# A change to a kernel

A Trainium2 kernel in Tile. Each change is traced through the code before it is run; then its result is given, and at the end why.

## The inputs

From the reference program:

~~~python
D_MODEL = 2048
BATCH = 1
SEQ = 256
DEPTH = 1
CHUNK = 64
Q_BLOCK = 128
EPS = 1e-6
MIX_WIDTH = D_MODEL
N_GROUPS = 4
GROUP_WIDTH = MIX_WIDTH // N_GROUPS
CONV_WIDTH = 3
POOL_WINDOWS = (2, 4, 8, 16)
POOL_GROUP_DIM = GROUP_WIDTH // len(POOL_WINDOWS)
GLA_HEADS = 4
GLA_VALUE_DIM = GROUP_WIDTH // GLA_HEADS
GLA_KEY_DIM = GLA_VALUE_DIM // 2
GLA_RANK = 16
GLA_TAU = 16.0
FOX_HEADS = 4
FOX_HEAD_DIM = GROUP_WIDTH // FOX_HEADS
FOX_GATE_BIAS = 3.0
D_FF = -(-8 * D_MODEL // (3 * 256)) * 256
IN_SPLITS = (
    GROUP_WIDTH, GROUP_WIDTH, GROUP_WIDTH,
    GROUP_WIDTH,
    GLA_HEADS * GLA_KEY_DIM, GLA_HEADS * GLA_KEY_DIM, GROUP_WIDTH, GROUP_WIDTH, GLA_RANK,
    GROUP_WIDTH, GROUP_WIDTH, GROUP_WIDTH, FOX_HEADS,
)
IN_COLS = sum(IN_SPLITS)
kernel_name = 'hybrid_conv_pool_gla_fox_trunk'
_first_inputs = setup_inputs
_narrow_inputs = setup_inputs
~~~

The reference program's inputs, by name, type and shape:

~~~text
x: float32 [1, 256, 2048]
norm_mix_g: float32 [1, 2048]
w_in: float32 [1, 2048, 5140]
conv_w: float32 [1, 3, 1, 512]
pool_w: float32 [1, 4, 128, 128]
pool_scale: float32 [1, 512]
gla_w_decay: float32 [1, 16, 256]
gla_b_decay: float32 [1, 256]
gla_out_g: float32 [1, 128]
fox_q_g: float32 [1, 128]
fox_k_g: float32 [1, 128]
fox_b_f: float32 [1, 4]
w_out: float32 [1, 2048, 2048]
norm_ffn_g: float32 [1, 2048]
w_gate: float32 [1, 2048, 5632]
w_up: float32 [1, 2048, 5632]
w_down: float32 [1, 5632, 2048]
~~~

## The kernel

This version passes the check below.

~~~python
from contextlib import ExitStack
import numpy as np
import concourse.bass as bass
import concourse.tile as tile
from concourse import mybir
from concourse._compat import with_exitstack
F32 = mybir.dt.float32
BF16 = mybir.dt.bfloat16
F32R = mybir.dt.float32r
U8 = mybir.dt.uint8
AF = mybir.ActivationFunctionType
ALU = mybir.AluOpType
AX = mybir.AxisListType
P = 128
T = 256
D = 2048
KT = D // P
FF = 5632
FT = FF // P
EPS = 1e-6
LOOK = 3
AHEAD = 200
WARM = 10
LEVELS = (32, 16, 8, 4, 2, 1)
CB, CC, CH, PU = 0, 512, 1024, 1536
GQ, GK, GV, GG, GA = 2048, 2304, 2560, 3072, 3584
FQ, FK, FV, FGATE = 3600, 4112, 4624, 5136
P_G1, P_G2, P_CONV, P_PSC, P_BDEC, P_OUTG, P_FQG, P_FKG, P_BF = 0, 16, 32, 44, 48, 50, 51, 52, 53
NPAR = 54
C_ID, C_ONE, C_CAUS, C_RST, C_CNT, NCON = 0, 128, 384, 640, 896, 960
def shape_constants():
    c = np.zeros((P, NCON), np.float32)
    i = np.arange(P)
    s, t = i[:, None], i[None, :]
    c[:, C_ID:C_ID + P] = s == t
    c[:, C_ONE:C_ONE + T] = 1.0
    c[:, C_CAUS + P:C_CAUS + T] = np.where(t <= s, 0.0, -1e30)
    c[:, C_RST:C_RST + T] = (np.arange(T) % 64) != 0
    for g in range(4):
        n = 2 << g
        c[:, C_CNT + 16 * g:C_CNT + 16 * (g + 1)] = np.float32(1.0) / np.minimum(np.arange(16) + 1, n).astype(np.float32)
    m = [(s // (2 * h) == t // (2 * h)) & (s // h != t // h) for h in LEVELS]
    m.append((s < 64) & (t >= 64))
    return c, np.stack(m, axis=1).astype(np.float32)
@with_exitstack
def trunk_kernel(ctx: ExitStack, tc: tile.TileContext, a, out):
    nc = tc.nc
    V, S, PE = nc.vector, nc.scalar, nc.tensor
    keep = ctx.enter_context(tc.tile_pool(name="keep", bufs=1))
    wpool = ctx.enter_context(tc.tile_pool(name="wpool", bufs=4))
    ev = ctx.enter_context(tc.tile_pool(name="ev", bufs=2))
    psA = ctx.enter_context(tc.tile_pool(name="psA", bufs=6, space=bass.MemoryType.PSUM))
    psM = ctx.enter_context(tc.tile_pool(name="psM", bufs=2, space=bass.MemoryType.PSUM))
    def acc():
        return psA.tile([P, 512], F32, name="acc")
    def misc():
        return psM.tile([P, 512], F32, name="misc")
    xT = keep.tile([P, KT, T], F32, name="xT")
    par = keep.tile([P, NPAR], F32, name="par")
    con = keep.tile([P, NCON], F32, name="con")
    u = keep.tile([P, KT, 2, T], F32R, name="u")
    rb = keep.tile([P, T], F32, name="rb")
    rcol = keep.tile([P, 2], F32, name="rcol")
    mixer = ExitStack()
    mx = mixer.enter_context(tc.tile_pool(name="mx", bufs=1))
    k4 = mixer.enter_context(tc.tile_pool(name="k4", bufs=7))
    k2 = mixer.enter_context(tc.tile_pool(name="k2", bufs=2))
    msk = mx.tile([P, 7, P], U8, name="msk")
    wdec = mx.tile([16, T], F32, name="wdec")
    poolw = mx.tile([P, 4, P], F32, name="poolw")
    y = mx.tile([P, KT, 2, T], F32R, name="y")
    wsm = y[:, 0:4].rearrange("p a b t -> p (a b t)").rearrange("p (k c) -> p k c", k=KT)
    wsm_raw = k2.tile([P, KT, 20], F32, name="wsm_raw", tag="ar", bufs=2)
    ident = con[:, C_ID:C_ID + P]
    ones = con[:, C_ONE:C_ONE + P]
    staged = {}
    issued = [0]
    total = a["wall"].shape[0]
    def stage_through(n, ahead=AHEAD, parts=1):
        while issued[0] <= min(n, total - 1):
            i = issued[0]
            raw = wpool.tile([P, 1024], F32, name="raw", bufs=3)
            hi = wpool.tile([P, 1024], F32R, name="hi")
            lo = wpool.tile([P, 1024], F32R, name="lo")
            with tc.high_priority(offset=ahead):
                for q in range(parts):
                    c = slice(q * 1024 // parts, (q + 1) * 1024 // parts)
                    nc.sync.dma_start(out=raw[:, c], in_=a["wall"][i][:, c])
                    S.copy(out=hi[:, c], in_=raw[:, c])
                    V.tensor_tensor(out=lo[:, c], in0=raw[:, c], in1=hi[:, c].bitcast(F32), op=ALU.subtract)
            staged[i] = (hi, lo)
            issued[0] += 1
    tasks = []
    used = [0]
    def side(n):
        while n > 0 and tasks:
            try:
                next(tasks[0])
                n -= 1
            except StopIteration:
                tasks.pop(0)
    def next_chunk():
        i = used[0]
        used[0] += 1
        stage_through(i + LOOK)
        return staged.pop(i)
    def block_fm(rhs, order, steps=0, tail=False):
        b = [acc(), acc()]
        n = len(order)
        for c0 in range(0, n, 4):
            hi, lo = next_chunk()
            hi = hi.rearrange("p (k c) -> p k c", k=4)
            lo = lo.rearrange("p (k c) -> p k c", k=4)
            for kk in range(4):
                k = order[c0 + kk]
                first, last = c0 + kk == 0, c0 + kk == n - 1
                if tail:
                    continue
                for m in range(2):
                    cs = slice(m * P, (m + 1) * P)
                    def whole():
                        PE.matmul(b[m], lhsT=hi[:, kk, cs], rhs=rhs[:, k], start=first, stop=last)
                    def rest():
                        PE.matmul(b[m][:, T:], lhsT=lo[:, kk, cs], rhs=rhs[:, k, 0], start=False, stop=False,
                                  skip_group_check=True)
                    for f in (whole, rest) if first else (rest, whole):
                        f()
            if tail:
                turns = [(kk, m) for kk in range(4) for m in range(2)]
                if c0 + 4 == n:
                    turns = [(kk, m) for m in range(2) for kk in range(4)]
                for kk, m in turns:
                    k = order[c0 + kk]
                    cs = slice(m * P, (m + 1) * P)
                    o = b[m][:, :T]
                    PE.matmul(o, lhsT=hi[:, kk, cs], rhs=rhs[:, k, 0], start=c0 + kk == 0, stop=False)
                    PE.matmul(o, lhsT=hi[:, kk, cs], rhs=rhs[:, k, 1], start=False, stop=False)
                    PE.matmul(o, lhsT=lo[:, kk, cs], rhs=rhs[:, k, 0], start=False, stop=c0 + kk == n - 1)
            side(steps)
        return b
    def block_lead():
        b = [acc(), acc()]
        for k0 in range(0, KT, 2):
            if k0 % 4 == 0:
                hi, lo = [v.rearrange("p (k c) -> p k c", k=4) for v in next_chunk()]
            def whole():
                for k in (k0, k0 + 1):
                    for m in range(2):
                        PE.matmul(b[m], lhsT=hi[:, k % 4, m * P:(m + 1) * P], rhs=u[:, k], start=k == 0,
                                  stop=k == KT - 1)
            def rest():
                for k in (k0, k0 + 1):
                    for m in range(2):
                        PE.matmul(b[m][:, T:], lhsT=lo[:, k % 4, m * P:(m + 1) * P], rhs=u[:, k, 0], start=False,
                                  stop=False, skip_group_check=True)
            end = k0 + 2 == KT
            for f in (rest, whole) if end else (whole, rest):
                f()
        return b
    def block_tm(steps=0):
        b = [acc(), acc()]
        for c0 in range(0, KT, 2):
            hi, lo = next_chunk()
            hi = hi.rearrange("p (k c) -> p k c", k=2)
            lo = lo.rearrange("p (k c) -> p k c", k=2)
            for kk in range(2):
                k = c0 + kk
                for t in range(2):
                    ts = slice(t * P, (t + 1) * P)
                    PE.matmul(b[t], lhsT=u[:, k, 0, ts], rhs=hi[:, kk], start=k == 0, stop=False)
                    PE.matmul(b[t], lhsT=u[:, k, 1, ts], rhs=hi[:, kk], start=False, stop=False)
                    PE.matmul(b[t], lhsT=u[:, k, 0, ts], rhs=lo[:, kk], start=False, stop=k == KT - 1)
            side(steps)
        return b
    def halves(bank):
        t1 = ev.tile([P, T], F32, name="t1")
        S.copy(out=t1, in_=bank[:, T:])
        t2 = ev.tile([P, T], F32, name="t2")
        V.tensor_tensor(out=t2, in0=bank[:, :T], in1=t1, op=ALU.add)
        return t2
    def split_into(dst, src):
        S.copy(out=dst[:, 0], in_=src)
        V.tensor_tensor(out=dst[:, 1], in0=src, in1=dst[:, 0].bitcast(F32), op=ALU.subtract)
    def split_scaled(dst, src, scale):
        S.activation(out=dst[:, 0], in_=src, func=AF.Copy, scale=scale)
        V.scalar_tensor_tensor(out=dst[:, 1], in0=src, scalar=scale, in1=dst[:, 0].bitcast(F32),
                               op0=ALU.mult, op1=ALU.subtract)
    def rsqrt_of(dst, src, pool, mul, n):
        v = pool.tile([P, n], F32, name=f"rs_v{n}")
        V.tensor_scalar(out=v, in0=src, scalar1=mul, scalar2=EPS, op0=ALU.mult, op1=ALU.add)
        r = pool.tile([P, n], F32, name=f"rs_r{n}")
        S.activation(out=r, in_=v, func=AF.Sqrt)
        V.reciprocal(out=r, in_=r)
        q = pool.tile([P, n], F32, name=f"rs_q{n}")
        V.tensor_tensor(out=q, in0=r, in1=r, op=ALU.mult)
        V.tensor_tensor(out=q, in0=q, in1=v, op=ALU.mult)
        V.tensor_scalar(out=q, in0=q, scalar1=-0.5, scalar2=1.5, op0=ALU.mult, op1=ALU.add)
        V.tensor_tensor(out=dst, in0=r, in1=q, op=ALU.mult)
    def token_rstd(sq):
        ps = misc()
        for t in range(2):
            PE.matmul(ps[:, t:t + 1], lhsT=sq[:, t * P:(t + 1) * P], rhs=con[:, C_ONE:C_ONE + 1], start=True, stop=True)
        rsqrt_of(rcol, ps[:, 0:2], ev, 1.0 / D, 2)
        yield
        yield
        ps2 = misc()
        for t in range(2):
            dg = ev.tile([P, P], F32, name="dg")
            V.tensor_scalar(out=dg, in0=ident, scalar1=rcol[:, t:t + 1], scalar2=None, op0=ALU.mult)
            PE.matmul(ps2[:, t * P:(t + 1) * P], lhsT=ones, rhs=dg, start=True, stop=True)
        S.copy(out=rb, in_=ps2[:, :T])
        yield
    first = tc.high_priority(offset=1000)
    first.__enter__()
    idle = k2.tile([P, 512], BF16, name="idle", tag="ee", bufs=1)
    V.memset(idle, 0.0)
    S.copy(out=rcol, in_=idle[:, 0:2])
    warm = misc()
    for i in range(WARM):
        PE.matmul(warm, lhsT=idle[:, 0:P], rhs=idle, start=True, stop=True)
    def split_u(k):
        g = par[:, P_G1 + k:P_G1 + k + 1]
        S.activation(out=u[:, k, 0], in_=xT[:, k], func=AF.Copy, scale=g)
        V.scalar_tensor_tensor(out=u[:, k, 1], in0=xT[:, k], scalar=g, in1=u[:, k, 0].bitcast(F32),
                               op0=ALU.mult, op1=ALU.subtract)
    nc.scalar.dma_start(out=par, in_=a["par"])
    V.memset(wsm.bitcast(F32), 0.0)
    for j in range(4):
        for h in (0, 2):
            ks = slice(4 * j + h, 4 * j + h + 2)
            nc.sync.dma_start(out=xT[:, ks], in_=a["xT"][:, ks])
            if h == 0:
                stage_through(j, 0, 2)
            split_u(4 * j + h)
            split_u(4 * j + h + 1)
    nc.sync.dma_start(out=wsm_raw, in_=a["wsm"])
    first.__exit__(None, None, None)
    nc.sync.dma_start(out=con, in_=a["con"])
    nc.sync.dma_start(out=wdec, in_=a["wdec"])
    msk_raw = k4.tile([P, 7, P], F32, name="msk_raw", tag="k4")
    nc.sync.dma_start(out=msk_raw, in_=a["msk"])
    nc.sync.dma_start(out=poolw, in_=a["poolw"])
    sq = mx.tile([P, T], F32, name="sq")
    bs = acc()
    def first_norm():
        for j in range(4):
            part = k4.tile([P, 4, T], F32, name="sqp", tag="k4")
            S.activation(out=part, in_=xT[:, 4 * j:4 * j + 4], func=AF.Square)
            if j == 0:
                total_sq = part
            else:
                V.tensor_tensor(out=total_sq, in0=total_sq, in1=part, op=ALU.add)
            yield
        half = total_sq[:, 0:2]
        V.tensor_tensor(out=half, in0=half, in1=total_sq[:, 2:4], op=ALU.add)
        V.tensor_tensor(out=sq, in0=half[:, 0], in1=half[:, 1], op=ALU.add)
    def split_small():
        for c, w, s0 in ((0, 16, 0), (32, 4, 16)):
            S.copy(out=wsm[:, :, c:c + w], in_=wsm_raw[:, :, s0:s0 + w])
            V.tensor_tensor(out=wsm[:, :, 64 + c:64 + c + w], in0=wsm_raw[:, :, s0:s0 + w],
                            in1=wsm[:, :, c:c + w].bitcast(F32), op=ALU.subtract)
    def log_sigmoid(m, e, part, shape):
        S.activation(out=e, in_=e, func=AF.Exp, scale=-1.0)
        yield
        z = k2.tile(shape, F32, name="lsz", tag="qe", bufs=2)[part]
        V.tensor_scalar(out=z, in0=e, scalar1=2.0, scalar2=None, op0=ALU.add)
        w = k2.tile(shape, F32, name="lsw", tag="ke", bufs=2)[part]
        V.reciprocal(out=w, in_=z)
        yield
        yield
        yield
        yield
        V.tensor_tensor(out=z, in0=e, in1=w, op=ALU.mult)
        V.tensor_tensor(out=w, in0=z, in1=z, op=ALU.mult)
        yield
        V.tensor_scalar(out=e, in0=w, scalar1=1.0 / 13, scalar2=None, op0=ALU.mult)
        for c in (11, 9, 7, 5, 3):
            V.scalar_tensor_tensor(out=e, in0=e, scalar=1.0 / c, in1=w, op0=ALU.add, op1=ALU.mult)
            yield
        V.scalar_tensor_tensor(out=e, in0=e, scalar=1.0, in1=z, op0=ALU.add, op1=ALU.mult)
        V.scalar_tensor_tensor(out=m, in0=e, scalar=-2.0, in1=m, op0=ALU.mult, op1=ALU.add)
        yield
    gqT = k2.tile([P, 2, T], F32, name="gqT", bufs=1)
    gkT = k2.tile([P, 2, T], F32, name="gkT", bufs=1)
    cum = k2.tile([P, 2, T], F32, name="cum", bufs=1)
    pt = [k2.tile([P, 4, P], F32, name=f"pt{i}", bufs=1) for i in range(3)]
    fcum = mx.tile([36, T], F32, name="fcum")
    fmin = mx.tile([36, T], F32, name="fmin")
    fe = mx.tile([36, T], F32, name="fe")
    fhl = [mx.tile([36, T], F32R, name=f"fhl{i}") for i in range(2)]
    sel = mx.tile([36, 512], F32R, name="sel")
    fcol = mx.tile([P, 2, 4], F32, name="fcol")
    fsel = slice(32, 36)
    def gates():
        t1 = k2.tile([36, 512], F32, name="sm1", tag="qe", bufs=2)
        S.copy(out=t1, in_=bs[64:100])
        t2 = k2.tile([36, 512], F32, name="sm2", tag="ke", bufs=2)
        V.tensor_tensor(out=t2, in0=bs[0:36], in1=t1, op=ALU.add)
        z = k2.tile([36, T], F32, name="smz", tag="qe", bufs=2)
        V.tensor_tensor(out=z, in0=t2[:, :T], in1=t2[:, T:], op=ALU.add)
        V.tensor_tensor(out=z, in0=z, in1=rb[0:36], op=ALU.mult)
        yield
        fs = slice(32, 36)
        bf = par[fs, P_BF:P_BF + 1]
        V.tensor_scalar(out=fmin[fs], in0=z[fs], scalar1=bf, scalar2=0.0, op0=ALU.add, op1=ALU.min)
        S.activation(out=fe[fs], in_=z[fs], func=AF.Abs, bias=bf)
        ps = misc()
        for f in range(2):
            PE.matmul(ps[:, f * T:(f + 1) * T], lhsT=wdec[:, f * P:(f + 1) * P], rhs=z[0:16], start=True, stop=True)
        m = k2.tile([P, 2, T], F32, name="gm", tag="ar", bufs=2)
        e = k2.tile([P, 2, T], F32, name="ge", tag="ee", bufs=1)
        for f in range(2):
            bd = par[:, P_BDEC + f:P_BDEC + f + 1]
            pf = ps[:, f * T:(f + 1) * T]
            V.tensor_scalar(out=m[:, f], in0=pf, scalar1=bd, scalar2=0.0, op0=ALU.add, op1=ALU.min)
            S.activation(out=e[:, f], in_=pf, func=AF.Abs, bias=bd)
        yield
        yield from log_sigmoid(m, e, slice(0, P), [P, 2, T])
        for f in range(2):
            V.tensor_tensor_scan(out=cum[:, f], data0=con[:, C_RST:C_RST + T], data1=m[:, f], initial=0.0,
                                 op0=ALU.mult, op1=ALU.add)
        yield
    def forget():
        fs = slice(32, 36)
        yield from log_sigmoid(fmin[fs], fe[fs], fs, [36, T])
        V.tensor_tensor_scan(out=fcum[fs], data0=con[fs, C_ONE:C_ONE + T], data1=fmin[fs], initial=0.0,
                             op0=ALU.mult, op1=ALU.add)
        V.tensor_scalar(out=sel[fs].rearrange("p (h q) -> p h q", h=4),
                        in0=ident[fs, 32:36, None].broadcast_to([4, 4, P]), scalar1=-1.0, scalar2=None, op0=ALU.mult)
        V.tensor_copy(out=fhl[0][fs], in_=fcum[fs])
        V.tensor_tensor(out=fhl[1][fs], in0=fcum[fs], in1=fhl[0][fs].bitcast(F32), op=ALU.subtract)
        yield
        yield
        ps = misc()
        for t in range(2):
            PE.transpose(out=ps[:, t * 4:t * 4 + 4], in_=fcum[fs, t * P:(t + 1) * P], identity=ident[fs, 32:36])
        V.tensor_copy(out=fcol.rearrange("p t h -> p (t h)"), in_=ps[:, 0:8])
        yield
    def scores(qe, ke, pairs):
        banks = [misc(), misc()]
        for n, (st, tt) in enumerate(pairs):
            for h in range(4):
                b = slice(64 * (h % 2), 64 * (h % 2) + 64)
                c = 2 * n + h // 2
                PE.matmul(banks[h % 2][:, c * P:(c + 1) * P], lhsT=ke[b, h // 2, st * P:(st + 1) * P],
                          rhs=qe[b, h // 2, tt * P:(tt + 1) * P], start=True, stop=True)
        return [x[:, :2 * len(pairs) * P].rearrange("p (c t) -> p c t", t=P) for x in banks]
    def gla():
        V.tensor_copy(out=msk, in_=msk_raw)
        a64 = None
        args = [(gqT, gkT)]
        for li in range(9):
            if li < 8:
                ar = k2.tile([P, 2, T], F32, name="ar", bufs=2)
                if li < 6:
                    h = LEVELS[li]
                    cv = cum.rearrange("p f (n two h) -> p (f n) two h", two=2, h=h)
                    av = ar.rearrange("p f (n two h) -> p (f n) two h", two=2, h=h)
                    ref = cv[:, :, 0, h - 1:h].broadcast_to([P, T // h, h])
                    V.tensor_tensor(out=av[:, :, 0], in0=ref, in1=cv[:, :, 0], op=ALU.subtract)
                    V.tensor_tensor(out=av[:, :, 1], in0=cv[:, :, 1], in1=ref, op=ALU.subtract)
                else:
                    cv = cum.rearrange("p f (c t) -> p f c t", c=4)
                    av = ar.rearrange("p f (c t) -> p f c t", c=4)
                    def last(c):
                        return cv[:, :, c, 63:64].broadcast_to([P, 2, 64])
                    if li == 6:
                        for c in (0, 2):
                            V.tensor_tensor(out=av[:, :, c], in0=last(c), in1=cv[:, :, c], op=ALU.subtract)
                            V.tensor_copy(out=av[:, :, c + 1], in_=cv[:, :, c + 1])
                        a64 = av
                    else:
                        V.tensor_tensor(out=av[:, :, 0], in0=a64[:, :, 0], in1=last(1), op=ALU.add)
                        V.tensor_tensor(out=av[:, :, 1], in0=last(1), in1=cv[:, :, 1], op=ALU.subtract)
                        V.tensor_copy(out=av[:, :, 2], in_=cv[:, :, 2])
                        V.tensor_tensor(out=av[:, :, 3], in0=cv[:, :, 3], in1=last(2), op=ALU.add)
                yield
                ee = k2.tile([P, 2, T], F32, name="ee", bufs=1)
                S.activation(out=ee, in_=ar, func=AF.Exp, scale=1.0 / 16)
                qe = k2.tile([P, 2, T], F32, name="qe", bufs=2)
                V.tensor_tensor(out=qe, in0=gqT, in1=ee, op=ALU.mult)
                yield
                ke = k2.tile([P, 2, T], F32, name="ke", bufs=2)
                V.tensor_tensor(out=ke, in0=gkT, in1=ee, op=ALU.mult)
                args.append((qe, ke))
                yield
            if li == 1:
                yield
                yield
            qa, ka = args.pop(0)
            if li < 8:
                for ps, dst in zip(scores(qa, ka, ((0, 0), (1, 1))), pt):
                    if li == 0:
                        V.tensor_tensor(out=dst, in0=ps, in1=ident[:, None, :].broadcast_to([P, 4, P]), op=ALU.mult)
                    else:
                        V.copy_predicated(out=dst, mask=msk[:, li - 1][:, None, :].broadcast_to([P, 4, P]), data=ps)
                    yield
            else:
                for ps, e in zip(scores(qa, ka, ((0, 1),)), range(2)):
                    S.copy(out=pt[2][:, 2 * e:2 * e + 2], in_=ps)
                yield
    def head_rstd(dst, src, n):
        s2 = k2.tile([P, n, P], F32, name="hsq", tag="ar", bufs=2)
        S.activation(out=s2, in_=src, func=AF.Square)
        V.tensor_reduce(out=dst, in_=s2, axis=AX.X, op=ALU.add)
    def gla_out(gv, sgg):
        ob = k4.tile([P, 2, 4, P], F32, name="ob", tag="k4")
        ss = mx.tile([P, 8], F32, name="gss")
        for t in range(2):
            ps = misc()
            for h in range(4):
                o = ps[:, h * P:(h + 1) * P]
                vs = slice(h * P, (h + 1) * P)
                if t == 0:
                    PE.matmul(o, lhsT=pt[h % 2][:, h // 2], rhs=gv[:, 0, vs], start=True, stop=True)
                else:
                    PE.matmul(o, lhsT=pt[2][:, 2 * (h % 2) + h // 2], rhs=gv[:, 0, vs], start=True, stop=False)
                    PE.matmul(o, lhsT=pt[h % 2][:, 2 + h // 2], rhs=gv[:, 1, vs], start=False, stop=True)
            S.copy(out=ob[:, t], in_=ps.rearrange("p (h v) -> p h v", h=4))
            head_rstd(ss[:, 4 * t:4 * t + 4], ob[:, t], 4)
            yield
        rs = mx.tile([P, 8], F32, name="grs")
        rsqrt_of(rs, ss, mx, 1.0 / P, 8)
        yield
        obv = ob.rearrange("p t h v -> p (t h) v")
        V.tensor_tensor(out=sgg, in0=sgg, in1=obv, op=ALU.mult)
        yield
        V.tensor_tensor(out=obv, in0=sgg, in1=rs[:, :, None].broadcast_to([P, 8, P]), op=ALU.mult)
        yield
        yield
        yield
        yield
        og = par[:, P_OUTG:P_OUTG + 1]
        for h in range(4):
            ps = misc()
            for t in range(2):
                PE.transpose(out=ps[:, t * P:(t + 1) * P], in_=ob[:, t, h], identity=ident)
            split_scaled(y[:, 8 + h], ps[:, :T], og)
            yield
    def fox_qk(qk, qkT):
        ss = mx.tile([P, 16], F32, name="fss")
        for i in range(4):
            head_rstd(ss[:, 4 * i:4 * i + 4], qk[i // 2][:, i % 2].rearrange("p (h d) -> p h d", h=4), 4)
            yield
        rs = mx.tile([P, 16], F32, name="frs")
        rsqrt_of(rs, ss, mx, 1.0 / P, 16)
        yield
        for i in range(2):
            qn = k4.tile([P, 8, P], F32, name="qn", tag="k4")
            V.tensor_tensor(out=qn, in0=qk[i].rearrange("p t (h d) -> p (t h) d", h=4),
                            in1=rs[:, 8 * i:8 * i + 8, None].broadcast_to([P, 8, P]), op=ALU.mult)
            yield
            yield
            yield
            qT = k4.tile([P, 4, T], F32, name="qT", tag="k4")
            g = par[:, P_FQG + i:P_FQG + i + 1]
            for h in range(4):
                ps = misc()
                for t in range(2):
                    PE.transpose(out=ps[:, t * P:(t + 1) * P], in_=qn[:, t * 4 + h], identity=ident)
                if i == 0:
                    V.tensor_scalar(out=qT[:, h], in0=ps[:, :T], scalar1=g, scalar2=float(P) ** -0.5,
                                    op0=ALU.mult, op1=ALU.mult)
                else:
                    S.activation(out=qT[:, h], in_=ps[:, :T], func=AF.Copy, scale=g)
                yield
            qkT.append(qT)
    def fox(qkT, fv):
        qT, kT = qkT
        mxv = mx.tile([P, 2, 4], F32, name="mxv")
        sm = mx.tile([P, 2, 4], F32, name="sm")
        fs = slice(32, 36)
        fb = k4.tile([P, 4, T], F32, name="fb", tag="k4")
        for e in range(2):
            ps = misc()
            for h in (2 * e, 2 * e + 1):
                for i in range(2):
                    PE.matmul(ps[:, (h % 2) * T:(h % 2 + 1) * T], lhsT=sel[fs, h * P:(h + 1) * P], rhs=fhl[i][fs],
                              start=i == 0, stop=i == 1)
            S.copy(out=fb[:, 2 * e:2 * e + 2], in_=ps.rearrange("p (h s) -> p h s", h=2))
            yield
        pr = []
        caus = con[:, None, C_CAUS + P:C_CAUS + T].broadcast_to([P, 4, P])
        for t in range(2):
            n = (t + 1) * P
            if t:
                lg = k4.tile([P, 4, n], F32, name="lg1", tag="k4")
            else:
                lg = k2.tile([P, 4, n], F32, name="lg0", tag="ke", bufs=2)
            V.tensor_tensor(out=lg[:, :, t * P:], in0=fb[:, :, t * P:n], in1=caus, op=ALU.add)
            if t:
                V.tensor_copy(out=lg[:, :, :P], in_=fb[:, :, :P])
            yield
            for h in range(4):
                ps = misc()
                PE.matmul(ps[:, :n], lhsT=qT[:, h, t * P:(t + 1) * P], rhs=kT[:, h, :n], start=True, stop=True)
                V.scalar_tensor_tensor(out=lg[:, h], in0=ps[:, :n], scalar=fcol[:, t, h:h + 1], in1=lg[:, h],
                                       op0=ALU.add, op1=ALU.add)
                yield
            V.tensor_reduce(out=mxv[:, t], in_=lg, axis=AX.X, op=ALU.max)
            yield
            yield
            V.tensor_tensor(out=lg, in0=lg, in1=mxv[:, t, :, None].broadcast_to([P, 4, n]), op=ALU.subtract)
            S.activation(out=lg, in_=lg, func=AF.Exp)
            yield
            yield
            V.tensor_reduce(out=sm[:, t], in_=lg, axis=AX.X, op=ALU.add)
            V.reciprocal(out=sm[:, t], in_=sm[:, t])
            yield
            yield
            V.tensor_tensor(out=lg, in0=lg, in1=sm[:, t, :, None].broadcast_to([P, 4, n]), op=ALU.mult)
            pr.append(lg)
            yield
            yield
        yield
        pT0 = k4.tile([P, 4, T], F32, name="pT0", tag="k4")
        pT1 = k2.tile([P, 4, P], F32, name="pT1", tag="qe", bufs=2)
        for h in range(5):
            if h < 4:
                ps = misc()
                PE.transpose(out=ps[:, 0:P], in_=pr[0][:, h], identity=ident)
                PE.transpose(out=ps[:, P:2 * P], in_=pr[1][:, h, 0:P], identity=ident)
                PE.transpose(out=ps[:, 2 * P:3 * P], in_=pr[1][:, h, P:], identity=ident)
                S.copy(out=pT0[:, h], in_=ps[:, :T])
                S.copy(out=pT1[:, h], in_=ps[:, T:T + P])
                yield
            if h:
                ps = misc()
                hs = slice((h - 1) * P, h * P)
                PE.matmul(ps[:, 0:T], lhsT=fv[:, 0, hs], rhs=pT0[:, h - 1], start=True, stop=False)
                PE.matmul(ps[:, P:T], lhsT=fv[:, 1, hs], rhs=pT1[:, h - 1], start=False, stop=True)
                split_into(y[:, 11 + h], ps[:, :T])
                yield
    def pool(pp):
        src = pp
        dfs = []
        for i in range(5):
            if i < 4:
                s = k4.tile([P, 4, 16 + T], F32, name="ps", tag="k4")
                d = 1 << i
                nc.gpsimd.memset(s[:, i:, 0:16], 0.0)
                nc.gpsimd.tensor_tensor(out=s[:, i:, 16:], in0=src[:, i:, 16:], in1=src[:, i:, 16 - d:16 + T - d],
                                        op=ALU.add)
                yield
                src = s
                df = k2.tile([P, T], F32, name="df", tag="ar", bufs=2)
                V.scalar_tensor_tensor(out=df[:, 16:], in0=s[:, i, 32:], scalar=1.0 / (2 * d), in1=pp[:, i, 32:],
                                       op0=ALU.mult, op1=ALU.subtract)
                V.tensor_tensor(out=df[:, :16], in0=s[:, i, 16:32], in1=con[:, C_CNT + 16 * i:C_CNT + 16 * i + 16],
                                op=ALU.mult)
                V.tensor_tensor(out=df[:, :16], in0=df[:, :16], in1=pp[:, i, 16:32], op=ALU.subtract)
                dfs.append(df)
                yield
            if i:
                ps = misc()
                PE.matmul(ps[:, :T], lhsT=poolw[:, i - 1], rhs=dfs[i - 1], start=True, stop=True)
                split_scaled(y[:, 3 + i], ps[:, :T], par[:, P_PSC + i - 1:P_PSC + i])
                yield
    every = list(range(KT))
    def fm(dst, steps, lead=False):
        b = block_lead() if lead else block_fm(u, every, steps)
        def finish():
            for m in range(2):
                V.tensor_tensor(out=dst[m], in0=halves(b[m]), in1=rb, op=ALU.mult)
        if lead:
            return finish
        finish()
    def tm(name, steps, func=AF.Copy):
        d = k4.tile([P, 2, 512], F32, name=name, tag="k4")
        b = block_tm(steps)
        for t in range(2):
            S.activation(out=d[:, t], in_=b[t], func=func, scale=rcol[:, t:t + 1])
        return d
    later = fm([gqT[:, m] for m in range(2)], 0, True)
    def finish_gq():
        yield from first_norm()
        split_small()
        yield from token_rstd(sq)
        later()
        V.tensor_scalar(out=gqT, in0=gqT, scalar1=0.125, scalar2=None, op0=ALU.mult)
        yield
    def small():
        for k in range(KT):
            PE.matmul(bs, lhsT=wsm[:, k], rhs=u[:, k], start=k == 0, stop=k == KT - 1)
        yield
    tasks.append(finish_gq())
    tasks.append(small())
    tasks.append(gates())
    fm([gkT[:, m] for m in range(2)], 2)
    tasks.append(gla())
    gv = tm("gv", 2)
    sgg = tm("sgg", 2, AF.Silu)
    tasks.append(gla_out(gv, sgg.rearrange("p t (h v) -> p (t h) v", h=4)))
    tasks.append(forget())
    fq = tm("fq", 2)
    fk = tm("fk", 2)
    qkT = []
    tasks.append(fox_qk((fq, fk), qkT))
    fv = tm("fv", 2)
    tasks.append(fox(qkT, fv))
    pp = k4.tile([P, 4, 16 + T], F32, name="pp", tag="k4")
    V.memset(pp[:, :, 0:16], 0.0)
    for j in range(2):
        fm([pp[:, 2 * j + m, 16:] for m in range(2)], 2)
    tasks.append(pool(pp))
    cu = k4.tile([P, 4, 2 + T], F32, name="cu", tag="k4")
    V.memset(cu[:, :, 0:2], 0.0)
    for j in range(2):
        fm([cu[:, 2 * j + m, 2:] for m in range(2)], 2)
    for j in range(2):
        hb = k2.tile([P, 2, T], F32, name="hb", tag="ar", bufs=2)
        hb = [hb[:, m] for m in range(2)]
        fm(hb, 2)
        for m in range(2):
            V.tensor_tensor(out=cu[:, 2 * j + m, 2:], in0=cu[:, 2 * j + m, 2:], in1=hb[m], op=ALU.mult)
    cy = k4.tile([P, 4, T], F32, name="cy", tag="k4")
    def conv():
        for i in range(4):
            def wj(j):
                return par[:, P_CONV + 4 * j + i:P_CONV + 4 * j + i + 1]
            V.tensor_scalar(out=cy[:, i], in0=cu[:, i, 2:], scalar1=wj(2), scalar2=None, op0=ALU.mult)
            for j in range(2):
                V.scalar_tensor_tensor(out=cy[:, i], in0=cu[:, i, j:j + T], scalar=wj(j), in1=cy[:, i],
                                       op0=ALU.mult, op1=ALU.add)
                yield
    tasks.insert(0, conv())
    for j in range(2):
        hb = k2.tile([P, 2, T], F32, name="hb", tag="ar", bufs=2)
        hb = [hb[:, m] for m in range(2)]
        fm(hb, 4)
        for m in range(2):
            i = 2 * j + m
            V.tensor_tensor(out=cy[:, i], in0=cy[:, i], in1=hb[m], op=ALU.mult)
            split_into(y[:, i], cy[:, i])
    side(10 ** 6)
    order = list(range(8, 16)) + list(range(4, 8)) + list(range(4))
    for j in range(KT // 2):
        b = block_fm(y, order)
        for m in range(2):
            i = 2 * j + m
            t2 = halves(b[m])
            V.tensor_tensor(out=xT[:, i], in0=t2, in1=xT[:, i], op=ALU.add)
            split_scaled(u[:, i], xT[:, i], par[:, P_G2 + i:P_G2 + i + 1])
            s1 = k2.tile([P, T], F32, name="s1", tag="ar", bufs=2) if i else sq
            nc.gpsimd.tensor_tensor(out=s1, in0=xT[:, i], in1=xT[:, i], op=ALU.mult)
            if i:
                nc.gpsimd.tensor_tensor(out=sq, in0=sq, in1=s1, op=ALU.add)
    mixer.close()
    ffn = ctx.enter_context(tc.tile_pool(name="ffn", bufs=1))
    hT = ffn.tile([P, FT, 2, T], F32R, name="hT")
    def finish_h(j, b):
        gt = halves(b[0])
        V.tensor_tensor(out=gt, in0=gt, in1=rb, op=ALU.mult)
        S.activation(out=gt, in_=gt, func=AF.Silu)
        up = halves(b[1])
        V.tensor_tensor(out=up, in0=up, in1=rb, op=ALU.mult)
        V.tensor_tensor(out=up, in0=up, in1=gt, op=ALU.mult)
        split_into(hT[:, j], up)
        yield
    for j in range(FT):
        if j == 0:
            early = block_fm(u, every)
            tasks += [token_rstd(sq), finish_h(0, early)]
        else:
            tasks.append(finish_h(j, block_fm(u, every, 2)))
            if j > 1:
                side(10)
    side(10)
    for j in range(KT // 2):
        tail = j == KT // 2 - 1
        b = block_fm(hT, list(range(FT)), tail=tail)
        for m in range(2):
            i = 2 * j + m
            t2 = ev.tile([P, T], F32, name="t2") if tail else halves(b[m])
            V.tensor_tensor(out=t2, in0=b[m][:, :T] if tail else t2, in1=xT[:, i], op=ALU.add)
            nc.sync.dma_start(out=out[i * P:(i + 1) * P], in_=t2)
def pack_columns(w, groups, per):
    rows = w.shape[0]
    parts = []
    for cols in groups:
        v = np.concatenate([w[:, lo:hi] for lo, hi in cols], axis=1)
        v = v.reshape(rows // (per * P), per, P, v.shape[1]).transpose(0, 2, 1, 3)
        parts.append(v.reshape(v.shape[0], P, -1))
    return parts
def lay_out(inputs):
    f = {k: np.asarray(v) for k, v in inputs.items()}
    w_in, w_out, w_down = f["w_in"][0], f["w_out"][0], f["w_down"][0]
    w_gu = np.concatenate([f["w_gate"][0], f["w_up"][0]], axis=1)
    a = {}
    a["xT"] = f["x"][0].T.reshape(KT, P, T).transpose(1, 0, 2)
    par = np.zeros((P, NPAR), np.float32)
    par[:, P_G1:P_G1 + KT] = f["norm_mix_g"][0].reshape(KT, P).T
    par[:, P_G2:P_G2 + KT] = f["norm_ffn_g"][0].reshape(KT, P).T
    par[:, P_CONV:P_CONV + 12] = f["conv_w"][0].reshape(12, P).T
    par[:, P_PSC:P_PSC + 4] = f["pool_scale"][0].reshape(4, P).T
    par[:, P_BDEC:P_BDEC + 2] = f["gla_b_decay"][0].reshape(2, P).T
    par[:, P_OUTG] = f["gla_out_g"][0]
    par[:, P_FQG] = f["fox_q_g"][0]
    par[:, P_FKG] = f["fox_k_g"][0]
    par[32:36, P_BF] = f["fox_b_f"][0]
    a["par"] = par
    a["con"], a["msk"] = shape_constants()
    a["wdec"] = f["gla_w_decay"][0]
    a["poolw"] = f["pool_w"][0].transpose(1, 0, 2)
    small = np.concatenate([w_in[:, GA:GA + 16], w_in[:, FGATE:FGATE + 4]], axis=1)
    a["wsm"] = small.reshape(KT, P, 20).transpose(1, 0, 2)
    def wide(c0, n=1):
        return [[(c0 + 256 * i, c0 + 256 * (i + 1))] for i in range(n)]
    parts = pack_columns(w_in, wide(GQ) + wide(GK), 4)
    parts += pack_columns(w_in, [[(c, c + 512)] for c in (GV, GG, FQ, FK, FV)], 2)
    parts += pack_columns(w_in, wide(PU, 2) + wide(CC, 2) + wide(CH, 2) + wide(CB, 2), 4)
    rows = np.concatenate([w_out[1024:], w_out[512:1024], w_out[:512]], axis=0)
    parts += pack_columns(rows, wide(0, 8), 4)
    parts += pack_columns(w_gu, [[(j * P, (j + 1) * P), (FF + j * P, FF + (j + 1) * P)] for j in range(FT)], 4)
    parts += pack_columns(w_down, wide(0, 8), 4)
    a["wall"] = np.concatenate(parts, axis=0)
    return {k: np.ascontiguousarray(v) for k, v in a.items()}
def kernel(**inputs):
    import concourse.bacc as bacc
    from concourse.bass_utils import run_bass_kernel_spmd
    arrays = lay_out(inputs)
    nc = bacc.Bacc("TRN2", target_bir_lowering=False, num_devices=1)
    a = {k: nc.dram_tensor("in_" + k, v.shape, mybir.dt.from_np(v.dtype), kind="ExternalInput").ap()
         for k, v in arrays.items()}
    out = nc.dram_tensor("out_T", (D, T), F32, kind="ExternalOutput").ap()
    with tile.TileContext(nc) as tc:
        trunk_kernel(tc, a, out)
    r = run_bass_kernel_spmd(nc, [{"in_" + k: v for k, v in arrays.items()}], core_ids=[0])
    return np.ascontiguousarray(r.results[0]["out_T"].T)[None]
~~~

## The check

Each version is built for the chip and then run in the instruction-level simulator with its race detector on. The run must end, and the outputs must be finite and agree with the reference within bounds. A version can fail by a data race, a semaphore race, a deadlock, NaN or inf, wrong values, a read of memory that it has not written, or a refusal by the build. The simulator fills memory that was never written with NaN and refuses most reads of bytes that still belong to an earlier tile. Tile gives a tile its slot at its first write; tiles of one tag take their slots in the order in which the code first writes them, while other ready work may be reordered; a deadlock over slots is found when the kernel is built.

## Change 1, to the kernel above

~~~diff
--- before.py
+++ after.py
@@ -79,7 +79,7 @@
     def stage_through(n, ahead=AHEAD, parts=1):
         while issued[0] <= min(n, total - 1):
             i = issued[0]
-            raw = wpool.tile([P, 1024], F32, name="raw", bufs=3)
+            raw = wpool.tile([P, 1024], F32, name="raw", bufs=4)
             hi = wpool.tile([P, 1024], F32R, name="hi")
             lo = wpool.tile([P, 1024], F32R, name="lo")
             with tc.high_priority(offset=ahead):
@@ -90,15 +90,15 @@
                     V.tensor_tensor(out=lo[:, c], in0=raw[:, c], in1=hi[:, c].bitcast(F32), op=ALU.subtract)
             staged[i] = (hi, lo)
             issued[0] += 1
-    tasks = []
+    tasks, others = [], []
     used = [0]
-    def side(n):
-        while n > 0 and tasks:
+    def side(n, queue=tasks):
+        while n > 0 and queue:
             try:
-                next(tasks[0])
+                next(queue[0])
                 n -= 1
             except StopIteration:
-                tasks.pop(0)
+                queue.pop(0)
     def next_chunk():
         i = used[0]
         used[0] += 1
@@ -137,6 +137,7 @@
                     PE.matmul(o, lhsT=hi[:, kk, cs], rhs=rhs[:, k, 1], start=False, stop=False)
                     PE.matmul(o, lhsT=lo[:, kk, cs], rhs=rhs[:, k, 0], start=False, stop=c0 + kk == n - 1)
             side(steps)
+            side(1, others)
         return b
     def block_lead():
         b = [acc(), acc()]
@@ -171,6 +172,7 @@
                     PE.matmul(b[t], lhsT=u[:, k, 1, ts], rhs=hi[:, kk], start=False, stop=False)
                     PE.matmul(b[t], lhsT=u[:, k, 0, ts], rhs=lo[:, kk], start=False, stop=k == KT - 1)
             side(steps)
+            side(1, others)
         return b
     def halves(bank):
         t1 = ev.tile([P, T], F32, name="t1")
@@ -234,12 +236,11 @@
             split_u(4 * j + h)
             split_u(4 * j + h + 1)
     nc.sync.dma_start(out=wsm_raw, in_=a["wsm"])
+    stage_through(4, 0)
+    nc.sync.dma_start(out=con, in_=a["con"])
+    stage_through(6, 0)
+    nc.sync.dma_start(out=wdec, in_=a["wdec"])
     first.__exit__(None, None, None)
-    nc.sync.dma_start(out=con, in_=a["con"])
-    nc.sync.dma_start(out=wdec, in_=a["wdec"])
-    msk_raw = k4.tile([P, 7, P], F32, name="msk_raw", tag="k4")
-    nc.sync.dma_start(out=msk_raw, in_=a["msk"])
-    nc.sync.dma_start(out=poolw, in_=a["poolw"])
     sq = mx.tile([P, T], F32, name="sq")
     bs = acc()
     def first_norm():
@@ -284,9 +285,8 @@
     gkT = k2.tile([P, 2, T], F32, name="gkT", bufs=1)
     cum = k2.tile([P, 2, T], F32, name="cum", bufs=1)
     pt = [k2.tile([P, 4, P], F32, name=f"pt{i}", bufs=1) for i in range(3)]
-    fcum = mx.tile([36, T], F32, name="fcum")
     fmin = mx.tile([36, T], F32, name="fmin")
-    fe = mx.tile([36, T], F32, name="fe")
+    fe = fcum = mx.tile([36, T], F32, name="fe")
     fhl = [mx.tile([36, T], F32R, name=f"fhl{i}") for i in range(2)]
     sel = mx.tile([36, 512], F32R, name="sel")
     fcol = mx.tile([P, 2, 4], F32, name="fcol")
@@ -430,6 +430,7 @@
         yield
         yield
         yield
+        yield
         og = par[:, P_OUTG:P_OUTG + 1]
         for h in range(4):
             ps = misc()
@@ -532,30 +533,30 @@
                 split_into(y[:, 11 + h], ps[:, :T])
                 yield
     def pool(pp):
-        src = pp
-        dfs = []
-        for i in range(5):
-            if i < 4:
-                s = k4.tile([P, 4, 16 + T], F32, name="ps", tag="k4")
-                d = 1 << i
-                nc.gpsimd.memset(s[:, i:, 0:16], 0.0)
-                nc.gpsimd.tensor_tensor(out=s[:, i:, 16:], in0=src[:, i:, 16:], in1=src[:, i:, 16 - d:16 + T - d],
-                                        op=ALU.add)
-                yield
+        ps2 = [mx.tile([P, 16 + T], F32, name=f"psum{e}") for e in range(2)]
+        for e in range(2):
+            V.memset(ps2[e][:, 0:16], 0.0)
+        for i in range(4):
+            src = pp[:, i]
+            for e in range(i + 1):
+                s = ps2[e % 2]
+                d = 1 << e
+                V.tensor_tensor(out=s[:, 16:], in0=src[:, 16:], in1=src[:, 16 - d:16 + T - d], op=ALU.add)
                 src = s
-                df = k2.tile([P, T], F32, name="df", tag="ar", bufs=2)
-                V.scalar_tensor_tensor(out=df[:, 16:], in0=s[:, i, 32:], scalar=1.0 / (2 * d), in1=pp[:, i, 32:],
-                                       op0=ALU.mult, op1=ALU.subtract)
-                V.tensor_tensor(out=df[:, :16], in0=s[:, i, 16:32], in1=con[:, C_CNT + 16 * i:C_CNT + 16 * i + 16],
-                                op=ALU.mult)
-                V.tensor_tensor(out=df[:, :16], in0=df[:, :16], in1=pp[:, i, 16:32], op=ALU.subtract)
-                dfs.append(df)
-                yield
-            if i:
-                ps = misc()
-                PE.matmul(ps[:, :T], lhsT=poolw[:, i - 1], rhs=dfs[i - 1], start=True, stop=True)
-                split_scaled(y[:, 3 + i], ps[:, :T], par[:, P_PSC + i - 1:P_PSC + i])
-                yield
+                if e % 2:
+                    yield
+            df = k2.tile([P, T], F32, name="df", tag="ar", bufs=2)
+            V.scalar_tensor_tensor(out=df[:, 16:], in0=s[:, 32:], scalar=1.0 / (2 * d), in1=pp[:, i, 32:],
+                                   op0=ALU.mult, op1=ALU.subtract)
+            V.tensor_tensor(out=df[:, :16], in0=s[:, 16:32], in1=con[:, C_CNT + 16 * i:C_CNT + 16 * i + 16],
+                            op=ALU.mult)
+            V.tensor_tensor(out=df[:, :16], in0=df[:, :16], in1=pp[:, i, 16:32], op=ALU.subtract)
+            yield
+            yield
+            ps = misc()
+            PE.matmul(ps[:, :T], lhsT=poolw[:, i], rhs=df, start=True, stop=True)
+            split_scaled(y[:, 4 + i], ps[:, :T], par[:, P_PSC + i:P_PSC + i + 1])
+            yield
     every = list(range(KT))
     def fm(dst, steps, lead=False):
         b = block_lead() if lead else block_fm(u, every, steps)
@@ -587,22 +588,25 @@
     tasks.append(small())
     tasks.append(gates())
     fm([gkT[:, m] for m in range(2)], 2)
+    msk_raw = k4.tile([P, 7, P], F32, name="msk_raw", tag="k4")
+    nc.sync.dma_start(out=msk_raw, in_=a["msk"])
     tasks.append(gla())
     gv = tm("gv", 2)
     sgg = tm("sgg", 2, AF.Silu)
     tasks.append(gla_out(gv, sgg.rearrange("p t (h v) -> p (t h) v", h=4)))
     tasks.append(forget())
     fq = tm("fq", 2)
-    fk = tm("fk", 2)
+    fk = tm("fk", 3)
     qkT = []
     tasks.append(fox_qk((fq, fk), qkT))
     fv = tm("fv", 2)
+    nc.sync.dma_start(out=poolw, in_=a["poolw"])
     tasks.append(fox(qkT, fv))
     pp = k4.tile([P, 4, 16 + T], F32, name="pp", tag="k4")
     V.memset(pp[:, :, 0:16], 0.0)
     for j in range(2):
         fm([pp[:, 2 * j + m, 16:] for m in range(2)], 2)
-    tasks.append(pool(pp))
+    others.append(pool(pp))
     cu = k4.tile([P, 4, 2 + T], F32, name="cu", tag="k4")
     V.memset(cu[:, :, 0:2], 0.0)
     for j in range(2):
@@ -623,7 +627,7 @@
                 V.scalar_tensor_tensor(out=cy[:, i], in0=cu[:, i, j:j + T], scalar=wj(j), in1=cy[:, i],
                                        op0=ALU.mult, op1=ALU.add)
                 yield
-    tasks.insert(0, conv())
+    others.append(conv())
     for j in range(2):
         hb = k2.tile([P, 2, T], F32, name="hb", tag="ar", bufs=2)
         hb = [hb[:, m] for m in range(2)]
@@ -633,6 +637,7 @@
             V.tensor_tensor(out=cy[:, i], in0=cy[:, i], in1=hb[m], op=ALU.mult)
             split_into(y[:, i], cy[:, i])
     side(10 ** 6)
+    side(10 ** 6, others)
     order = list(range(8, 16)) + list(range(4, 8)) + list(range(4))
     for j in range(KT // 2):
         b = block_fm(y, order)
~~~

### Trace

1. The hunks, in order.
- `raw` goes from `bufs=3` to `bufs=4`, which adds 4096 B per partition.
- `others` is a second task list, and `side(n, queue=tasks)` takes a queue. `block_fm` and `block_tm` call `side(1, others)` per chunk.
- `stage_through(4, 0)` and `stage_through(6, 0)` stage chunks 4 to 6 before `block_lead`. The `con` and `wdec` DMAs move inside the priority block.
- The `msk_raw` (tag k4) and `poolw` DMAs move later.
- `fe = fcum` becomes one tile.
- `gla_out` gains one yield.
- `pool` is rewritten on Vector with `psum0` and `psum1` in `mx`; its matmuls are reindexed.
- `tm("fk", 3)` replaces 2 steps per chunk. `pool` and `conv` go to `others`, drained after `tasks`.

2. Does SBUF still fit? Bytes per partition:
- keep: 16384+216+3840+32768+1024+8 = 54240.
- wpool: 16384 × 3 = 49152.
- ev: 2048+2048+1024+48 = 5168.
- mx before: msk 896, wdec 1024, poolw 2048, y 32768, sq/fcum/fmin/fe 4096, fhl 2048, sel 2048, small ones 576, together 45504. After: −1024 +2×1088 = 46656.
- k4: 7×4352 = 30464.
- k2: ar 4096, ee 2048, qe 4096, ke 4096, gqT/gkT/cum 6144, pt 6144, together 26624.

The total is 212304. The Trainium skill's SBUF page gives 224 − 16 ≈ 208 KiB usable. That leaves about 500 B. Rounding each tile to 32 B adds 8 (par), 24 (rcol) and 144 (six two-column tiles), giving 212480. It still fits, narrowly. Without the `fe`/`fcum` merge it would be 213504 and over. The FFN phase drops all of mx, k4 and k2 (103744) for `hT` (90112), so it is smaller.

3. Can early staging lock the `hi`/`lo` slots? Both have 4 slots. Chunks 0 to 3 fill them. `hi` of chunk 4 needs the slot of chunk 0, whose readers, the `block_lead` matmuls on k=0..3, stand later in the code. Those matmuls read `hi`/`lo` 0 and `u[:, 0..3]`, all written before chunk 4's copy, and write an `acc` bank with nothing ahead of it. Chunk 5 waits for k=4..7 and chunk 6 for k=8..11, with the same shape. Even if ACT and Vector stopped in order at chunk 4's copy, PE has all sixteen `u[:, k]` and chunks 0 to 3, so it proceeds. `raw` 4, 5 and 6 need only the splits of chunks 0, 1 and 2, already written. SP's `con` and `wdec` DMAs feed nothing in `block_lead`. No cycle.

4. Are chunks consumed in the right order? `issued` is 7 after setup. `next_chunk` for i=0..3 calls `stage_through(3..6)`, all no-ops. i=4 stages 7 into chunk 3's slot, whose readers are already written. From there the old rhythm holds to the last chunk through `min(n, total - 1)`.

5. Does `fe = fcum` lose data? `gates` writes `fe[fs]`. In `forget`, `log_sigmoid(fmin[fs], fe[fs], ...)` uses it as `e`; its last read is `V.scalar_tensor_tensor(out=m, in0=e, ...)` into `fmin`. Only then does the scan write `fcum[fs]` from `con` and `fmin`. All later reads want `fcum`. The order is tracked on one tile.

6. Step counts on `tasks`, by yields: finish_gq 8, small 1, gates 15, gla 43, gla_out 13, forget 15, fox_qk 19, fox 37. Budget: gk reaches 8, gv 24, sgg 40, fq 56, fk (3×8) 80, fv 96, the pp blocks 112, the cu blocks 128, the hb blocks 144, and the last two blocks cover the rest (151). So gates ends at 24; `gla` starts at 25, after the `msk_raw` DMA is written; gla_out ends at exactly 80.

7. k4 slots (7), in first-write order. sqp×4 are finished in finish_gq. msk_raw is read at step 25. Then gv, sgg (40), fq (56), ob (68), fk (80). ob, gv and sgg end by 80. Then fv, pp (96), qn0 (101), qT0 (104), qn1 (108), qT1 (111), cu (112). At cu the live ones are fv, pp, qT0, qn1, qT1, cu: six. fb (115) comes after qn1's last read at 114. lg1 (130) makes fv, pp, qT0, qT1, cu, fb, lg1: seven, which fits. pT0 (144) comes after the reads of qT0, qT1 and fb. `pool` no longer takes k4 tiles, so pressure falls.

8. `pool` by hand. For i=0, `psum0[16+t] = pp[16+t]+pp[15+t]`, d=1, window 2. For i=3: e=0 to `psum0`, e=1 (shift 2) to `psum1`, e=2 (shift 4) to `psum0`, e=3 (shift 8) to `psum1`; d=8, window 16. The lowest read is column 8, inside the pad; both pads are zeroed by `V.memset(ps2[e][:, 0:16], 0.0)` and every write starts at 16. Source and destination are always different tiles. `poolw[:, i]`, `y[:, 4 + i]` and `P_PSC + i` equal the old `i - 1` and `3 + i` forms. All operands are fp32 SBUF starting at partition 0, so the Vector engine's quadrant hazard does not arise. `poolw`'s DMA is written before `pool` is appended.

9. `conv` is now behind `pool`; is `cy` ready when read? `pool` yields 4 (odd e) + 12 = 16. It gets 8 steps in the cu blocks and 8 in the hb blocks, exactly 16. In the first of the last two blocks, the first `side(1, others)` pops `pool` without spending n and starts `conv`; four steps finish `cy[:, 0]` and `cy[:, 1]`, the very ones then multiplied by `hb`. The second block's four finish 2 and 3. `cu` was fully multiplied before `conv` was appended. There is no slack, but the count is exact.

10. The `ar` tag (2 slots) with `df` and `hb`: df0 at pool step 1 is read at 3, df1 5/7, df2 9/11, df3 14/16. The first hb is written between 12 and 13 and the second after 16, so no `df` is open at either. fox_qk's `hsq` is done by step 99.

11. PSUM `misc` (2 slots): `scores` holds two banks across yields, but `others` is empty then. In fox and `pool` each bank is written and read within one step.

12. `tasks` is only mutated in place (`+=`, `append`, `pop`), so the default argument stays the live list. After both drains `side(1, others)` does nothing in the projection and FFN.

13. Weighing: no fault found. The closest points are the space margin of a few hundred bytes and the exact `conv` count. The riskiest new access is the multiply reading `cy[:, 0]` and `cy[:, 1]`, closed by `side(1, others)` running four times per `block_fm` after `pool`'s sixteenth yield. The early `hi`/`lo` staging closes because chunk 0's matmuls need nothing written after it. The forecast is a pass, with a space refusal as the main remaining risk.

Verdict before the run: it passes the check (chance of passing: 87 in 100).

### Result

The version passed the check. It also gave the right result on a Trainium2 chip.

## Why change 1 passed

A near version deadlocked:

~~~text
DeadlockException: Deadlock detected!
Tile ps_1854 (needed by I-1855, InstMemset from kernel.py::544) is waiting for a slot of tag 'k4' of pool 'k4' (bufs=7); all of that tag's slots are held by cu_1749, fb_1810, fv_1320, pp_1497, ps_1783, qT_1611, qT_1730.
Tile t2_2263 (needed by I-2264, InstTensorTensor from kernel.py::182) is waiting for a slot of tag 't2' (without tag= or offset=, a tile's tag is its name) of pool 'ev' (bufs=2); all of that tag's slots are held by t2_2147, t2_2152.
[cut]
~~~

From that version to this one (the hunks that bear on the fault; one other is left out):

~~~diff
--- before.py
+++ after.py
@@ -287,7 +286,6 @@
     cum = k2.tile([P, 2, T], F32, name="cum", bufs=1)
     pt = [k2.tile([P, 4, P], F32, name=f"pt{i}", bufs=1) for i in range(3)]
-    fcum = mx.tile([36, T], F32, name="fcum")
     fmin = mx.tile([36, T], F32, name="fmin")
-    fe = mx.tile([36, T], F32, name="fe")
+    fe = fcum = mx.tile([36, T], F32, name="fe")
     fhl = [mx.tile([36, T], F32R, name=f"fhl{i}") for i in range(2)]
     sel = mx.tile([36, 512], F32R, name="sel")
@@ -536,28 +534,28 @@
                 yield
     def pool(pp):
-        src = pp
-        dfs = []
-        for i in range(5):
-            if i < 4:
-                s = k4.tile([P, 4, 16 + T], F32, name="ps", tag="k4")
-                d = 1 << i
-                V.memset(s[:, i:, 0:16], 0.0)
-                V.tensor_tensor(out=s[:, i:, 16:], in0=src[:, i:, 16:], in1=src[:, i:, 16 - d:16 + T - d],
-                                op=ALU.add)
-                yield
+        ps2 = [mx.tile([P, 16 + T], F32, name=f"psum{e}") for e in range(2)]
+        for e in range(2):
+            V.memset(ps2[e][:, 0:16], 0.0)
+        for i in range(4):
+            src = pp[:, i]
+            for e in range(i + 1):
+                s = ps2[e % 2]
+                d = 1 << e
+                V.tensor_tensor(out=s[:, 16:], in0=src[:, 16:], in1=src[:, 16 - d:16 + T - d], op=ALU.add)
                 src = s
-                df = k2.tile([P, T], F32, name="df", tag="ar", bufs=2)
-                V.scalar_tensor_tensor(out=df[:, 16:], in0=s[:, i, 32:], scalar=1.0 / (2 * d), in1=pp[:, i, 32:],
-                                       op0=ALU.mult, op1=ALU.subtract)
-                V.tensor_tensor(out=df[:, :16], in0=s[:, i, 16:32], in1=con[:, C_CNT + 16 * i:C_CNT + 16 * i + 16],
-                                op=ALU.mult)
-                V.tensor_tensor(out=df[:, :16], in0=df[:, :16], in1=pp[:, i, 16:32], op=ALU.subtract)
-                dfs.append(df)
-                yield
-            if i:
-                ps = misc()
-                PE.matmul(ps[:, :T], lhsT=poolw[:, i - 1], rhs=dfs[i - 1], start=True, stop=True)
-                split_scaled(y[:, 3 + i], ps[:, :T], par[:, P_PSC + i - 1:P_PSC + i])
-                yield
+                if e % 2:
+                    yield
+            df = k2.tile([P, T], F32, name="df", tag="ar", bufs=2)
+            V.scalar_tensor_tensor(out=df[:, 16:], in0=s[:, 32:], scalar=1.0 / (2 * d), in1=pp[:, i, 32:],
+                                   op0=ALU.mult, op1=ALU.subtract)
+            V.tensor_tensor(out=df[:, :16], in0=s[:, 16:32], in1=con[:, C_CNT + 16 * i:C_CNT + 16 * i + 16],
+                            op=ALU.mult)
+            V.tensor_tensor(out=df[:, :16], in0=df[:, :16], in1=pp[:, i, 16:32], op=ALU.subtract)
+            yield
+            yield
+            ps = misc()
+            PE.matmul(ps[:, :T], lhsT=poolw[:, i], rhs=df, start=True, stop=True)
+            split_scaled(y[:, 4 + i], ps[:, :T], par[:, P_PSC + i:P_PSC + i + 1])
+            yield
     every = list(range(KT))
     def fm(dst, steps, lead=False):
~~~

The weakest place is tag `k4` with its 7 slots, because `others.append(pool(pp))` now runs `pool` beside `fox`. During the `cu` and `hb` blocks, `fv`, `pp`, two `qT`, `cu` and `fb` are live together, which is six slots, and `lg1` later takes the seventh.

The near version still allocated `s = k4.tile([P, 4, 16 + T], F32, name="ps", tag="k4")` for each window. Its message lists exactly those six tiles plus `ps_1783`, while `ps_1854` waits at its memset. The add that writes the new sum reads the old one as `src`, so `ps_1783` cannot be freed before `ps_1854` has a slot. The six others still have readers in later code. The deciding rule is that a tile keeps its slot until its last use, and that the build deadlocks when none of the holders can reach theirs before the waiting tile gets a slot.

The passing version takes both running sums from `mx`: `ps2 = [mx.tile([P, 16 + T], F32, name=f"psum{e}") for e in range(2)]`. `pool` then needs no `k4` slot. In the earlier kernel `pool` did use `k4`, but `tasks.append(pool(pp))` queued it behind `fox`, whose tiles were finished by then.

The two sums cost 2176 B, and `fe = fcum` returns 1024 B. Without that merge the computed total would exceed the usable space of about 208 KiB.

The trace in hindsight. The forecast was right. Step 7 decided it: it counted `fv`, `pp`, `qT0`, `qT1`, `cu`, `fb` and `lg1` as seven and noted that `pool` takes no `k4` tile. Recounted, the 151 task yields, the 16 `pool` yields, the slot order and the 212304 B total all agree. One clause of step 8 is too wide: not all operands in `pool` are in SBUF, since `split_scaled` reads `ps` from PSUM; its conclusion stands, because every operand starts at partition 0. Step 7 left out `cy`, which is first written after step 144, when `pp`, `fb` and both `qT` have had their last reads. Step 13 ranked the space margin and the `conv` count as the closest points, although the `k4` count was the one the near run broke. The pass settles the space doubt of step 2 and the early staging doubt of step 3. No step rested on left-out lines.

To carry over. When a generator moves to a second queue that runs beside the first, recount the live tiles of every shared tag at each step, and look for a chained tile whose successor must get a slot before it can be released.
